# A change to a kernel

A Trainium2 kernel in raw Bass. Each change is traced through the code before it is run; then its result is given, and at the end why.

## The inputs

From the reference program:

~~~python
D_MODEL = 1024
BATCH = 1
SEQ = 256
DEPTH = 2
N_MIXERS = 2
N_A = (DEPTH + 1) // 2
N_B = DEPTH // 2
LRU_WIDTH = D_MODEL
N_LRU_BLOCKS = 4
LRU_BLOCK = LRU_WIDTH // N_LRU_BLOCKS
CONV_WIDTH = 4
LRU_C = 8.0
A_MIN = 0.9
A_MAX = 0.999
HEAD_DIM = 64
N_HEADS = D_MODEL // HEAD_DIM
Q_BLOCK = 128
D_FF = int(math.ceil(8 * D_MODEL / 3 / 256)) * 256
RMS_EPS = 1e-6
DEPTH_2 = 1
MOBA_HEADS = 8
MOBA_HEAD_DIM = 64
MOBA_BLOCK = 256
MOBA_TOPK = 3
MOBA_Q_CHUNK = 64
DIFF_HEADS = 4
DIFF_HEAD_DIM = 64
ATTN_Q_BLOCK = 128
ROPE_THETA = 10000.0
N_GROUPS = 4
EXPERTS_PER_GROUP = 8
N_EXPERTS = N_GROUPS * EXPERTS_PER_GROUP
EXPERT_TOPK = 2
D_EXPERT = 512
NORM_EPS = 1e-6
NEG_INF = -1e30
MOBA_WIDTH = MOBA_HEADS * MOBA_HEAD_DIM
DIFF_QK_WIDTH = DIFF_HEADS * 2 * DIFF_HEAD_DIM
DIFF_V_WIDTH = DIFF_HEADS * 2 * DIFF_HEAD_DIM
_SEGMENTS = (MOBA_WIDTH, MOBA_WIDTH, MOBA_WIDTH, DIFF_QK_WIDTH, DIFF_QK_WIDTH, DIFF_V_WIDTH, D_MODEL, D_MODEL)
IN_WIDTH = sum(_SEGMENTS)
def setup_inputs(seed=0):
    out = dict(first_inputs(seed))
    for name, value in second_inputs(seed + 1).items():
        if name != "x":
            out[name + "_2"] = value
    return out
def setup_inputs(seed=0):
    import zlib
    import numpy as np
    out = dict(_drawn_inputs(seed))
    spreads = {}
    factors = {'lru_gate_b': 8.0,
     'b_ada_2': 3.224,
     'norm1_g_2': 8.0,
     'lambda_q1_2': 8.0,
     'lambda_k1_2': 8.0,
     'lambda_k2_2': 8.0,
     'diff_subln_g_2': 8.0,
     'norm2_g_2': 5.242,
     'b_group_2': 7.684,
     'b_expert_2': 8.0,
     'final_g_2': 2.949}
    for name, (base, spread) in spreads.items():
        noise = np.random.default_rng([zlib.crc32(name.encode()), seed]).standard_normal(out[name].shape)
        drawn = base * np.exp(spread * noise) if base else spread * noise
        out[name] = jnp.asarray(drawn.astype(out[name].dtype))
    for name, factor in factors.items():
        out[name] = (out[name] * factor).astype(out[name].dtype)
    return out
~~~

## The kernel

This version passes the check below. Parts that the changes do not touch are left out, as marked.

~~~python
from contextlib import ExitStack
import numpy as np
import concourse.bass as bass
from concourse import mybir
F32 = mybir.dt.float32
F32R = mybir.dt.float32r
BF16 = mybir.dt.bfloat16
I32 = mybir.dt.int32
ALU = mybir.AluOpType
ACT = mybir.ActivationFunctionType
AX_X = mybir.AxisListType.X
P = 128
SEQ = 256
D = 1024
KC = D // P
TC = SEQ // P
# ... lines 17 to 20 left out
HD = 64
N_EXP, N_GRP, GRP = 32, 4, 8
D_EXP = 512
EC = D_EXP // P
SLOTS = 2 * SEQ
# ... lines 26 to 31 stand in the diff
LAM_INIT = 0.2
HALF = KC // 2
C_ID, C_AFTER, C_BEFORE, C_ONES, C_ROT, C_STICK, C_NEG = 0, 128, 256, 384, 512, 640, 1024
C_IOTA = 1408
C_ROW = C_IOTA + GRP
N_CONST = C_ROW + 1
# ... lines 38 to 43 left out
RING = [n for n in UNITS if not n.startswith("ffn")]
PLACES = 3
UNIT = 4096
FFN_UNIT = 6144
MATRIX = 4096
EXPERT = 3 * MATRIX
EXPERT_SLOTS = 3
# ... lines 51 to 68 left out
SPLIT = ["km", "vm", "qd", "kd", "vd", "gm0", "gm1", "gd0", "gd1", "pm", "pd", "out0", "out1"]
# ... lines 70 to 74 left out
ADA_GROUP = 4
ADA_EARLY = 10
def program(nc, a, mod_dram, out):
    with ExitStack() as ctx:
        def sb(name, shape, dt=F32):
            return ctx.enter_context(nc.sbuf_tensor(name, shape, dt))
        def sem(name):
            return ctx.enter_context(nc.semaphore(name))
        with (nc.sbuf_tensor("parts", [P, EXPERT], F32R) as parts, nc.sbuf_tensor("parts_f", [P, EXPERT], F32R) as parts_f,
              nc.sbuf_tensor("parts_0", [P, UNIT], F32R) as parts_0, nc.sbuf_tensor("parts_1", [P, UNIT], F32R) as parts_1,
              nc.sbuf_tensor("parts_2", [P, UNIT], F32R) as parts_2):
            pass
        wbuf = sb("wbuf", [P, EXPERT_SLOTS * EXPERT])
        ring_f = wbuf[:, 3 * MATRIX:6 * MATRIX]
        ring_a = wbuf[:, 6 * MATRIX:9 * MATRIX]
        xT = sb("xT", [P, KC, SEQ])
        with nc.sbuf_tensor("big_parts", [P, 2048 + 9728], F32R) as big_parts:
            pass
# ... lines 93 to 98 stand in the diff
            pass
        rstd = sb("rstd", [P, SEQ])
        ada = sb("ada", [P, 48])
        gain = sb("gain", [P, 2, KC])
        small = sb("small", [P, 400])
        bias36 = sb("bias36", [P, N_GRP + N_EXP])
        info = sb("info", [1, 3 * N_EXP], I32)
        turned_mod = cols[:, R_CW:R_CW + 2 * KC]
        both_parts = small[:, 324:324 + N_ROUTE]
        before_half, ones_half, mask_half = count_half[:, 0:P], count_half[:, P:2 * P], count_half[:, 2 * P:2 * P + 2 * N_EXP]
        ps = ctx.enter_context(nc.psum_tensor("ps", [P, 8, 512], F32))
        ident = cst[:, C_ID:C_ID + P]
        after = cst[:, C_AFTER:C_AFTER + P]
        before = cst[:, C_BEFORE:C_BEFORE + P]
        ones = cst[:, C_ONES:C_ONES + P]
# ... lines 114 to 119 left out
        def flat(lo, n):
            return big[:, lo:lo + n]
        def fm(lo, k=KC):
# ... lines 123 to 149 left out
        rope = flat(TMP, 512)
        rope_t = flat(TMP + 512, 512)
        rope_u = flat(TMP + 1024, 512)
        ada_place = [wbuf[:, at:at + UNIT].rearrange("p (j f) -> p j f", j=ADA_GROUP) for at in (2 * MATRIX, 3 * MATRIX + FFN_UNIT)]
        c_row = wbuf[:, 6 * MATRIX - D:6 * MATRIX]
# ... lines 155 to 182 stand in the diff
        HI_AT = (FFN_UNIT, 0)
        X_AT = (MATRIX, FFN_UNIT + MATRIX)
        x_part = [parts_f[:, at:at + KC * SEQ].rearrange("p (k t) -> p k t", k=KC) for at in X_AT]
        merged_part = x_part
        qm_part = [region.rearrange("p (k t) -> p k t", k=4) for region in (big_parts[:, WORK:WORK + 1024], parts[:, 2 * MATRIX:2 * MATRIX + 1024])]
        qd_part = [parts[:, at:at + 1024].rearrange("p (k t) -> p k t", k=4) for at in (2 * MATRIX + 1024, 2 * MATRIX + 2048)]
# ... lines 189 to 224 left out
            sem(n) for n in ("osq_done", "osum_done", "oroot_done", "on_ready"))
        gate_done, gate_ev = sem("gate_done"), sem("gate_ev")
        merged_ready = sem("merged_ready")
        mod_stored, mod_turned, route_sum, route_shift = (sem(n) for n in ("mod_stored", "mod_turned", "route_sum", "route_shift"))
        part_done, part_ev, row_sq, half_ms, row_rstd, logit_read, zero_ready, h2_hi, h2_lo = (
# ... lines 230 to 237 stand in the diff
        def steps(name):
            return [sem(f"{name}_first"), sem(f"{name}_more")]
        xw_ready, gu_done, silu_done, hid_done, hidT_pe, hidT_ev, down_done, y_ev, comb_ready = (
            steps(n) for n in ("xw_ready", "gu_done", "silu_done", "hid_done", "hidT_pe", "hidT_ev", "down_done", "y_ev", "comb_ready"))
        more_done = sem("more_done")
        w_hi, w_lo, in_hi, in_lo = (sem(n) for n in ("w_hi", "w_lo", "in_hi", "in_lo"))
        rows_end, rows_kept, gate_in, final_in = (sem(n) for n in ("rows_end", "rows_kept", "gate_in", "final_in"))
# ... lines 245 to 247 left out
        def unit_view(name):
            at = RING.index(name) % PLACES * UNIT
# ... lines 250 to 255 left out
        def unit_parts(name):
            k = 4 if name[0] in "po" else KC
            hi, lo = HI_AT[SPLIT.index(name) % 2], (parts_0, parts_1, parts_2)[RING.index(name) % PLACES]
# ... lines 259 to 319 left out
        gu_place = [wbuf[:, s * EXPERT:s * EXPERT + 2 * MATRIX].rearrange("p (m k f) -> p m k f", m=2, k=KC) for s in range(EXPERT_SLOTS)]
        d_place = [kf(wbuf[:, s * EXPERT + 2 * MATRIX:(s + 1) * EXPERT], EC) for s in range(EXPERT_SLOTS)]
        def window(start, w):
            at = nc.s_assert_within(start + w * WIN, 0, SLOTS, skip_runtime_bounds_check_because="w * WIN is less than the expert's slots, which end by SLOTS, or w is 0")
            return bass.ds(at, WIN)
# ... lines 325 to 329 left out
        def load_gate_up(eng, s, e):
            for m, w in enumerate(("w_gate_2", "w_up_2")):
                eng.dma_start(gu_place[s][:, m], a[w][0, bass.ds(e, 1)].rearrange("e (p k) f -> p (e k) f", k=KC)).then_inc(gu_loaded[s], 16)
        def load_down(eng, s, e):
            eng.dma_start(d_place[s], a["w_down_2"][0, bass.ds(e, 1)].rearrange("e p k f -> p (e k) f")).then_inc(d_loaded[s], 16)
        block = ctx.enter_context(nc.Block())
        @block.sync
        def _(sp):
# ... lines 338 to 373 left out
            sp.dma_start(cst[:, 0:C_ONES], a["constants"][:, 0:C_ONES]).then_inc(const_in, 16)
            sp.dma_start(cst[:, C_ROT:], a["constants"][:, C_ROT:]).then_inc(const_in, 16)
            sp.dma_start(bias36[:], a["rows"][:, 0:N_GRP + N_EXP].to_broadcast([P, N_GRP + N_EXP])).then_inc(lam_in, 16)
            sp.dma_start(small[:, 0:4 * HD], a["rows"][:, N_GRP + N_EXP:].to_broadcast([P, 4 * HD])).then_inc(lam_in, 16)
# ... lines 378 to 390 left out
            load_gate_up(sp, 0, 0)
            sp.wait_ge(h_ready, 4 * KC)
            sp.dma_start(rope, a["rope"]).then_inc(rope_in, 16)
            for name in RING[RING.index("qd"):]:
# ... lines 395 to 404 stand in the diff
                sp.wait_ge(down_done[0], e + 1)
                load_down(sp, s, e + EXPERT_SLOTS)
            sp.wait_ge(mod_stored, 48)
            sp.wait_ge(spread_pe, 2)
            for h in range(2):
                sp.dma_start(gate_tile[h * WIN:(h + 1) * WIN], mod_dram[2:3, h * 512:(h + 1) * 512].to_broadcast([WIN, 512])).then_inc(gate_in, 16)
            sp.wait_ge(info_ready, 1)
# ... lines 412 to 416 left out
            sp.wait_ge(gu_done[0], e + 1)
            for j in range(LAST_PARTS):
                ks = slice(j * KC // LAST_PARTS, (j + 1) * KC // LAST_PARTS)
                for m, w in enumerate(("w_gate_2", "w_up_2")):
                    sp.dma_start(gu_place[s][:, m, ks], a[w][0, e].rearrange("(p k) f -> p k f", k=KC)[:, ks]).then_inc(last_loaded[j], 16)
            sp.wait_ge(down_done[0], e + 1 - EXPERT_SLOTS)
            load_down(sp, s, e)
            sp.wait_ge(gu_done[0], N_EXP + 1)
            sp.dma_start(final_row.rearrange("p h f -> p (h f)"), a["final_row"].to_broadcast([P, D])).then_inc(final_in, 16)
# ... lines 426 to 429 left out
            sp.wait_ge(stored, 16 * 2 * TC)
        @block.gpsimd
        def _(pool):
            wait_used(pool, f"ffn0_{FFN_STEPS - 1}")
            pool.dma_start(c_row, a["c_2"].to_broadcast([P, D])).then_inc(c_in, 16)
# ... lines 435 to 439 left out
            for v, at in enumerate((gain[:, 1], ada[:, 24:32], ada[:, 40:48])):
                pool.dma_start(mod_dram[v].rearrange("(k p) -> p k", p=P), at, allow_slow_non_contiguous=True).then_inc(mod_stored, 16)
            pool.wait_ge(mod_stored, 48)
            pool.dma_start(turned_mod.rearrange("p (v k) -> p v k", v=2), mod_dram[0:2].rearrange("v (p k) -> p v k", k=KC)).then_inc(mod_turned, 16)
            pool.wait_ge(av_done, PAIRS)
# ... lines 445 to 471 stand in the diff
            def link(ins):
                n_chain[0] += 1
                ins.then_inc(act_ch, 1)
                act.wait_ge(act_ch, n_chain[0])
# ... lines 476 to 482 left out
            def norm_root(n):
                act.wait_ge(sum_done, n + 1)
                link(nc.scalar.activation(rstd[:], ps[:, SUM_BANK[n], 0:SEQ], ACT.Ln, scale=1.0 / D, bias=eps_col))
                nc.scalar.activation(rstd[:], rstd[:], ACT.Exp, scale=-0.5).then_inc(root_done, 1)
            def norm_shift(n, shift):
                for k in range(KC):
                    act.wait_ge(h_part, KC * (n - 3) + k + 1)
                    nc.scalar.activation(hT[:, k], hT[:, k], ACT.Identity, bias=ada[:, shift + k:shift + k + 1]).then_inc(h_ready, 1)
            def copy_pair(name, dst, func=ACT.Copy, scale=1.0):
                wait_tile(act, name)
                nc.scalar.activation(dst, bank(name), func, scale=scale).then_inc(evac_sem(name), 1)
# ... lines 494 to 502 left out
            nc.scalar.activation(small[:, 272:280], small[:, 272:280], ACT.Ln, bias=1.0).then_inc(sp8_ready, 1)
            def split_g(slot, loads):
                act.wait_ge(fi_loaded[slot], 32 * loads)
                nc.scalar.activation(fg_part[0], ffn_views(slot)[0], ACT.Copy).then_inc(fg_hi, 1)
            def split_u(slot):
                nc.scalar.activation(fu_part[0], ffn_views(slot)[1], ACT.Copy).then_inc(fu_hi, 1)
# ... lines 509 to 543 left out
            for hf in range(2):
                act.wait_ge(tanh_kept, hf + 1)
                half = tb[:, HALF * hf:HALF * hf + HALF]
                nc.scalar.activation(half, half, ACT.Sqrt).then_inc(mult_done, 1)
            def ffn_norm(n, layer):
                norm_square(n)
                norm_root(n)
                for k in range(KC):
                    act.wait_ge(h_part, KC * layer + k + 1)
                    nc.scalar.activation(h_part_of[0][:, k], hT[:, k], ACT.Copy).then_inc(fh_hi, 1)
# ... lines 554 to 639 left out
            for b in range(4):
                nc.scalar.activation(x_part[0][:, 2 * b:2 * b + 2], hT[:, 2 * b:2 * b + 2], ACT.Copy).then_inc(fh_hi, 1)
# ... lines 642 to 665 left out
            def pt_copy(u):
# ... lines 667 to 669 left out
                nc.scalar.activation(ptb[u % 2], ps[:, 2 + u % 2, 0:384], ACT.Copy).then_inc(pt_evac, 1)
            def av_copy(c):
                act.wait_ge(av_done, c + 1)
                nc.scalar.activation((qm_part[0] if c < 4 else qd)[:, c % 4], ps[:, 6 + c % 2, 0:256], ACT.Copy).then_inc(av_evac, 1)
            def gate(c):
                act.wait_ge(gate_done, c + 1)
                nc.scalar.activation((gm if c < 4 else gd)[:, 2 * (c % 4):2 * (c % 4) + 2], ps[:, c % 2, :], ACT.Tanh, scale=0.5).then_inc(gate_ev, 1)
# ... lines 677 to 698 left out
            nc.scalar.activation(sums, sums, ACT.Exp, scale=-0.5).then_inc(oroot_done, 1)
            for i in range(2):
                act.wait_ge(on_ready, i + 1)
                nc.scalar.activation(qd_part[0][:, 2 * i:2 * i + 2], qd[:, 2 * i:2 * i + 2], ACT.Copy).then_inc(in_hi, 1)
            hi_unit("out0")
            for i in range(4):
                act.wait_ge(merged_ready, i + 1)
                nc.scalar.activation(merged_part[0][:, 2 * i:2 * i + 2], gm[:, 2 * i:2 * i + 2], ACT.Copy).then_inc(in_hi, 1)
            hi_unit("out1")
            order = (0, 2, 1, 3)
            for i, q in enumerate(order):
                act.wait_ge(htok_pe, i + 1)
# ... lines 711 to 714 left out
            act.wait_ge(row_sq, 4)
            for c in range(TC):
                ins = nc.scalar.activation(small[:, 294 + c:295 + c], small[:, 289 + 2 * c:290 + 2 * c], ACT.Ln, scale=1.0 / D, bias=small[:, 292 + c:293 + c])
            link(ins)
            nc.scalar.activation(small[:, 294:296], small[:, 294:296], ACT.Exp, scale=-0.5).then_inc(row_rstd, 1)
# ... lines 720 to 727 stand in the diff
                                           bias=small[:, 96 + c:97 + c], accum_out=small[:, 110 + c:111 + c])
            ins.then_inc(gexp_done, 1)
            for q in range(4):
# ... lines 731 to 751 stand in the diff
                    act.wait_ge(more_done, before_more + w + 1)
                act_window(0, e)
            act.add_instruction(mybir.InstLoadActFuncSet(name=nc.get_next_instruction_name(), act_func_set_id=EXP_LN_TABLE, ins=[], outs=[]))
            for c in range(TC):
# ... lines 756 to 762 left out
                nc.scalar.activation(small[:, 294 + c:295 + c], small[:, 294 + c:295 + c], ACT.Exp, scale=-0.5).then_inc(fin_rstd, 1)
        @block.vector
        def _(dve):
            n_chain = [0]
            def link(ins):
                n_chain[0] += 1
                ins.then_inc(dve_ch, 1)
                dve.wait_ge(dve_ch, n_chain[0])
# ... lines 771 to 779 left out
            nc.vector.memset(ones, 1.0).then_inc(ones_ready, 1)
# ... lines 781 to 798 left out
            def subtract(lo, whole, hi, hi_sem, count, done):
                dve.wait_ge(hi_sem, count)
                nc.vector.tensor_tensor(lo, whole, hi.bitcast(F32), ALU.subtract).then_inc(done, 1)
# ... lines 802 to 888 left out
            def lo_half(name, i):
                hi, lo = (halves(v)[i] for v in unit_parts(name))
# ... lines 891 to 923 left out
            def ada_product(u, j):
                w, at = ada_place[u % 2][:, j], ADA_GROUP * u + j
# ... lines 926 to 1055 left out
            for i in range(4):
# ... lines 1057 to 1059 left out
                nc.vector.scalar_tensor_tensor(out=g2, in0=g2, scalar=1.0, in1=bank(f"ym{i}").rearrange("p (k t) -> p k t", k=2), op0=ALU.add, op1=ALU.mult).then_inc(evac_sem(f"ym{i}"), 1)
# ... lines 1061 to 1066 left out
            for i in range(4):
# ... lines 1068 to 1071 left out
                nc.vector.scalar_tensor_tensor(out=g2, in0=g2, scalar=1.0, in1=bank(f"yd{i}").rearrange("p (k t) -> p k t", k=2), op0=ALU.add, op1=ALU.mult).then_inc(evac_sem(f"yd{i}"), 1)
                wait_evac(dve, f"yd{i}")
                nc.vector.tensor_tensor(gm[:, 2 * i:2 * i + 2], gm[:, 2 * i:2 * i + 2], g2, ALU.add).then_inc(merged_ready, 1)
# ... lines 1075 to 1087 left out
            def sm(lo, n=1):
                return small[:, lo:lo + n]
# ... lines 1090 to 1095 left out
            for h in range(2):
                rows = slice(h * WIN, (h + 1) * WIN)
# ... lines 1098 to 1100 left out
            V.memset(zero_half, 0.0).then_inc(zero_ready, 1)
            dve.wait_ge(row_sq, 2)
            V.tensor_scalar(sm(292, 2), sm(288, 4).rearrange("p (c h) -> p h c", c=TC)[:, 0], 1.0 / D, EPS, ALU.mult, ALU.add).then_inc(half_ms, 1)
            dve.wait_ge(part_done, 1)
            V.tensor_copy(part_logits, ps[:, 4, 0:SEQ]).then_inc(part_ev, 1)
# ... lines 1106 to 1114 left out
            V.tensor_scalar(sm(96, 2), sm(GMAX, 2), -1.0, None, ALU.mult).then_inc(gmax_done, 1)
# ... lines 1116 to 1133 left out
            V.tensor_tensor(sm(112, 2), sm(T2, 2), sm(118, 2), ALU.subtract).then_inc(m2_ready, 1)
            first_max(own, GRP, T2, own, 116)
            for lo, chosen in ((O1, first), (O2, own)):
                ins = V.tensor_tensor(spread_out(lo), chosen.unsqueeze(2).to_broadcast([P, TC, N_GRP, GRP]), group_of, ALU.mult)
            link(ins)
            V.tensor_tensor(mask_half, sm(O1, 64), sm(O2, 64), ALU.add).then_inc(mask_ready, 1)
# ... lines 1140 to 1157 stand in the diff
            link(V.reciprocal(sm(154, 2), sm(154, 2)))
            link(V.tensor_tensor(sm(156, 2), sm(154, 2), sm(114, 2), ALU.mult))
            for i, lo in enumerate((384, 386, 154, 156)):
                for c in range(TC):
                    ins = V.tensor_scalar(spread[:, i // 2, (i % 2) * SEQ + c * P:(i % 2) * SEQ + (c + 1) * P], ident, sm(lo + c), None, ALU.mult)
            ins.then_inc(spread_ready, 1)
            link(V.tensor_tensor(sm(32, 32), sm(32, 32), sm(START, 32), ALU.subtract))
# ... lines 1165 to 1177 stand in the diff
            link(ins)
# ... lines 1179 to 1190 stand in the diff
                    ins = V.scalar_tensor_tensor(out=(comb, comb_t)[i][q], in0=slot_bc[:, i * SEQ:(i + 1) * SEQ], scalar=row_slot[:, bass.ds(at, 1)],
                                                 in1=weight_bc[:, i * SEQ:(i + 1) * SEQ], op0=ALU.is_equal, op1=ALU.mult)
                ins.then_inc(comb_ready[q], 1)
                dve.wait_ge(comb_ready[q], 2 * count + (1 if q else 2))
# ... lines 1195 to 1201 stand in the diff
                    dve.wait_ge(more_done, before_more + w + 1)
                dve_window(0, e, e)
            def add_rows(c, hf):
                at = x_tok[:, c, hf * 512:(hf + 1) * 512]
                V.tensor_tensor(at, ps[:, 4 + 2 * c + hf, :], at, ALU.add).then_inc(fin_add, 1)
            def half_mean(c):
                dve.wait_ge(fin_sq, 2 * c + 1)
                V.tensor_scalar(small[:, 292 + c:293 + c], small[:, 288 + 2 * c:289 + 2 * c], 1.0 / D, EPS, ALU.mult, ALU.add).then_inc(fin_half, 1)
# ... lines 1210 to 1218 left out
            for c in range(TC):
                dve.wait_ge(fin_rstd, c + 1)
                dve.wait_ge(fin_add, 2 * TC)
                for hf in range(2):
                    at = (slice(None), c, slice(hf * 512, (hf + 1) * 512))
                    V.scalar_tensor_tensor(out=otok[at], in0=x_tok[at], scalar=small[:, 294 + c:295 + c], in1=final_row[:, hf], op0=ALU.mult, op1=ALU.mult).then_inc(fin_ev, 1)
        @block.tensor
        def _(pe):
            mm = nc.tensor.matmul
# ... lines 1228 to 1307 left out
            def ffn(layer):
                base = layer * FFN_STEPS
                def half(w, b, wait_rows):
# ... lines 1311 to 1355 left out
            def scores(c):
# ... lines 1357 to 1362 left out
                for lo, hi, ks, q0 in ((0, 256, 0, 0), (256, 384, P, P)):
                    for h in range(2):
                        rows = slice(h * HD, (h + 1) * HD)
# ... lines 1366 to 1441 left out
            def pair_scores(c):
# ... lines 1443 to 1445 left out
                for h in range(2):
                    rows = slice(h * HD, (h + 1) * HD)
                    mm(ps[:, 4 + h, 0:128], q[rows, c4, 0:P], k[rows, c4, 0:P], start=True, stop=True)
                for h in range(2):
                    rows = slice(h * HD, (h + 1) * HD)
# ... lines 1451 to 1519 left out
            for i in range(4):
                if i == 2:
                    pe.wait_ge(route_sum, 1)
                    mm(ps[:, 7, 0:N_ROUTE], ones, small[:, 160:160 + N_ROUTE], start=True, stop=True).then_inc(route_shift, 1)
# ... lines 1524 to 1530 left out
            for b in range(4):
# ... lines 1532 to 1536 left out
                for c in range(TC):
                    for k in range(2 * b, 2 * b + 2):
                        ins = nc.tensor.transpose(ps[:, 2 * c + k // 4, (k % 4) * P:(k % 4 + 1) * P], xT[:, k, c * P:(c + 1) * P], ident)
                    if b % 2 == 1:
                        ins.then_inc(htok_pe, 1)
            pe.wait_ge(part_ev, 1)
            for c in range(TC):
# ... lines 1544 to 1581 stand in the diff
                        rows = slice(h * WIN, (h + 1) * WIN)
                        ins = mm(ps[:, 4 + 2 * c + h, :], comb[q][rows, c * P:(c + 1) * P], yE[q][rows, :], start=False, stop=stop, skip_group_check=True)
                    if stop:
                        ins.then_inc(y2_done, 1)
# ... lines 1586 to 1605 stand in the diff
                for i, j in enumerate((0, 1, 0, 1)):
                    for h in range(2):
                        ins = mm(ps[h * WIN:(h + 1) * WIN, 2, :], hidT[:, j, (i // 2) * WIN:(i // 2 + 1) * WIN], d_place[s][:, i, h * 512:(h + 1) * 512],
                                 start=(i == 0), stop=(i == EC - 1))
                ins.then_inc(down_done[q], 1)
            def expert(e, s, loads):
                def combine_previous():
                    pe.wait_ge(y_ev[0], e + 1)
                    pe.wait_ge(comb_ready[0], 2 * e + 1)
                    combine(0)
                n_more, before_more = more_windows(pe, e)
                with pe.If(n_more > 0), pe.Fori(0, n_more) as w:
                    pe.wait_ge(y_ev[0], e + 1)
                    pe_window(1, before_more + w, s, loads, lambda: None)
                    pe.wait_ge(y_ev[1], before_more + w + 1)
                    pe.wait_ge(comb_ready[1], 2 * (before_more + w) + 2)
# ... lines 1622 to 1632 stand in the diff
def constant_arrays():
    i = np.arange(P)
    table = np.zeros((P, N_CONST), np.float32)
    table[:, C_ID:C_ID + P] = np.eye(P)
    table[:, C_AFTER:C_AFTER + P] = np.where(i[:, None] >= i[None, :], -1.0, 0.0)
    table[:, C_BEFORE:C_BEFORE + P] = i[:, None] < i[None, :]
    table[:, C_ONES:C_ONES + P] = 1.0
    half = HD // 2
# ... lines 1641 to 1655 left out
    slots = np.broadcast_to(np.arange(SLOTS, dtype=np.float32), (P, SLOTS)).copy()
# ... lines 1657 to 1690 left out
~~~

## The check

Each version is built for the chip and then run in the instruction-level simulator with its race detector on. The run must end, and the outputs must be finite and agree with the reference within bounds. A version can fail by a data race, a semaphore race, a deadlock, NaN or inf, wrong values, a read of memory that it has not written, or a refusal by the build. The simulator fills memory that was never written with NaN and refuses most reads of bytes that still belong to an earlier tile.

## Change 1, to the kernel above

~~~diff
--- before.py
+++ after.py
@@ -26,6 +26,7 @@
 SC = SLOTS // P
 WIN = 64
 SLOT_PAD = SLOTS + WIN
+FIRST = 256
 EPS = 1e-6
 SCALE = HD ** -0.5
 NEG = -1e30
@@ -93,6 +94,8 @@
         with nc.sbuf_tensor("big_half", [P, 2 * (2048 + 9728)], BF16) as big_half:
             pass
         big = sb("big", [P, 2048 + 9728])
+        with nc.sbuf_tensor("cst_parts", [P, N_CONST], F32R) as cst_parts:
+            pass
         cst = sb("cst", [P, N_CONST])
         cols = sb("cols", [P, N_ROWS_A + N_ROWS_B])
         with nc.sbuf_tensor("rstd_half", [P, 2 * SEQ], BF16) as count_half:
@@ -155,28 +158,32 @@
         pbuf = [flat(TMP + 384 * i, 384) for i in range(2)]
         ptb = [flat(TMP + 768 + 384 * i, 384) for i in range(2)]
         h2tok = flat(2048, 2048).rearrange("p (c f) -> p c f", c=TC)
-        h2_part = [big_parts[:, lo:lo + 2048].rearrange("p (c f) -> p c f", c=TC) for lo in (0, 2048)]
-        pick = big_parts[:, 4096:5120].rearrange("p (c s) -> p c s", c=TC)
+        h2_low = big_parts[:, 2048:4096].rearrange("p (c f) -> p c f", c=TC)
+        h2_high = big_parts[:, 5120:5120 + KC * SLOT_PAD].rearrange("p (k s) -> p k s", k=KC)[:, :, FIRST:FIRST + TC * P]
+        pick = [region.rearrange("p (c s) -> p c s", c=TC) for region in (big_parts[:, 4096:4608], cst_parts[:, C_STICK:C_STICK + 512])]
         x_tok = xT.rearrange("p k t -> p (k t)").rearrange("p (c f) -> p c f", c=TC)
         def turned_at(rows, q):
             return rows[:, q // 2].rearrange("t (k p) -> t p k", k=KC)[:, (q % 2) * (P // 2):(q % 2 + 1) * (P // 2)]
+        def high_at(q):
+            return h2_high[:, :, q // 2 * P:(q // 2 + 1) * P].rearrange("t k p -> t p k")[:, (q % 2) * (P // 2):(q % 2 + 1) * (P // 2)]
         gate_tile = flat(10752, 512)
         final_row = wbuf[:, 2 * EXPERT:2 * EXPERT + D].rearrange("p (h f) -> p h f", h=2)
-        part_logits = flat(9728, SEQ)
+        part_logits = flat(5120, SEQ)
         zero_half = big_half[:, 2 * 10752:2 * 10752 + 512]
-        slot_no = flat(5120, SLOTS)
-        pick_t = flat(5632, SLOTS)
+        slot_no = flat(9728, SLOTS)
+        pick_t = flat(10240, FIRST)
         xs = flat(5120, KC * SLOT_PAD).rearrange("p (k s) -> p k s", k=KC)
         spread = flat(10752, 1024).rearrange("p (j t) -> p j t", j=2)
         slot_bc, weight_bc = flat(9728, 512), flat(10240, 512)
         xw = [flat(2048 + i * KC * WIN, KC * WIN).rearrange("p (k s) -> p k s", k=KC) for i in range(EXPERT_SLOTS)]
-        xw_more = flat(3584, KC * WIN).rearrange("p (k s) -> p k s", k=KC)
+        xw_more = flat(11264, KC * WIN).rearrange("p (k s) -> p k s", k=KC)
         silE, hidE = flat(4096, 256), flat(4352, 256)
+        first_silE, first_hidE = rstd[:], cst[:, C_STICK + 512:C_STICK + 768]
         hidT = flat(4608, 2 * P).rearrange("p (j s) -> p j s", j=2)
         yE = [flat(512 * q, 512) for q in range(2)]
         comb = [flat(1024 + 256 * q, SEQ) for q in range(2)]
         comb_t = [flat(1536 + 256 * q, SEQ) for q in range(2)]
-        row_slot, row_slot_t = flat(4864, SEQ // WIN * N_EXP), flat(1536, SEQ // WIN * N_EXP)
+        row_slot, row_slot_t = flat(4864, SEQ // WIN * N_EXP), flat(4608, SEQ // WIN * N_EXP)
         otok = flat(2048, 2048).rearrange("p (c f) -> p c f", c=TC)
         h2tok_square = flat(5120, 2048).rearrange("p (i f) -> p i f", i=4)
         w_route, route_t = (flat(TMP + 512 * i, KC * WIN).rearrange("p (k n) -> p k n", k=KC) for i in range(2))
@@ -230,8 +237,8 @@
             sem(n) for n in ("part_done", "part_ev", "row_sq", "half_ms", "row_rstd", "logit_read", "zero_ready", "h2_hi", "h2_lo"))
         logit_done, gexp_done, gmax_done, e2_done, m2_ready, mask_ready, pos_done = (
             sem(n) for n in ("logit_done", "gexp_done", "gmax_done", "e2_done", "m2_ready", "mask_ready", "pos_done"))
-        htok_pe, htok_ev, pick_ready, spread_ready, gather_pe, gather_ev, spread_pe, spread_ev = (
-            sem(n) for n in ("htok_pe", "htok_ev", "pick_ready", "spread_ready", "gather_pe", "gather_ev", "spread_pe", "spread_ev"))
+        htok_pe, first_gu, pick_ready, spread_ready, gather_pe, gather_ev, spread_pe, spread_ev = (
+            sem(n) for n in ("htok_pe", "first_gu", "pick_ready", "spread_ready", "gather_pe", "gather_ev", "spread_pe", "spread_ev"))
         info_ready = sem("info_ready")
         gu_loaded = [sem(f"gu_loaded{i}") for i in range(EXPERT_SLOTS)]
         d_loaded = [sem(f"d_loaded{i}") for i in range(EXPERT_SLOTS)]
@@ -395,10 +402,11 @@
                 load_unit(name)
             wait_used(sp, "pd")
             load_down(sp, 0, 0)
+            load_down(sp, 2, 2)
             wait_used(sp, "out1")
-            for e in range(1, EXPERT_SLOTS):
-                load_gate_up(sp, e, e)
-                load_down(sp, e, e)
+            load_gate_up(sp, 1, 1)
+            load_down(sp, 1, 1)
+            load_gate_up(sp, 2, 2)
             def load_next(e, s):
                 sp.wait_ge(gu_done[0], e + 1 + EXPERT_SLOTS)
                 load_gate_up(sp, s, e + EXPERT_SLOTS)
@@ -445,27 +453,30 @@
             pool.dma_start(w_route, a["w_route"].rearrange("p (k n) -> p k n", k=KC)).then_inc(route_in, 16)
             pool.wait_ge(x_ready, 4 * 6)
             pool.dma_start(slot_no, a["slot_numbers"]).then_inc(slotno_in, 16)
-            for i, q in enumerate((0, 2, 1, 3)):
-                pool.wait_ge(h2_hi, i + 1)
-                nc.gpsimd.tensor_tensor(turned_at(h2_part[1], q), turned_at(h2tok, q), turned_at(h2_part[0], q).bitcast(F32), ALU.subtract).then_inc(h2_lo, 1)
             pool.wait_ge(info_ready, 1)
+            n_more = pool.value_load(info[0:1, N_EXP:N_EXP + 1], min_val=0, max_val=SEQ // WIN - 1)
+            with pool.If(n_more > 0), pool.Fori(0, n_more) as w:
+                pool.wait_ge(gather_ev, KC)
+                pool.wait_ge(spread_pe, 2)
+                nc.gpsimd.tensor_copy(xw_more, xs[:, :, window(0, w + 1)]).then_inc(xw_ready[1], 1)
+                pool.wait_ge(more_done, w + 1)
+            pool.wait_ge(info_ready, 2)
             def expert(e, s):
                 start = start_of(pool, e)
                 n_more, before_more = more_windows(pool, e)
                 with pool.If(n_more > 0), pool.Fori(0, n_more) as w:
-                    pool.wait_ge(gather_ev, KC)
+                    pool.wait_ge(gather_ev, 2 * KC)
                     pool.wait_ge(rows_end, 1)
                     nc.gpsimd.tensor_copy(xw_more, xs[:, :, window(start, w + 1)]).then_inc(xw_ready[1], 1)
                     pool.wait_ge(more_done, before_more + w + 1)
-                pool.wait_ge(gather_ev, KC)
+                pool.wait_ge(gather_ev, 2 * KC)
                 pool.wait_ge(rows_end, 1)
                 pool.wait_ge(gu_done[0], e + 1)
                 nc.gpsimd.tensor_copy(xw[s], xs[:, :, window(start, 0)]).then_inc(xw_ready[0], 1)
-            with pool.Fori(0, N_EXP // EXPERT_SLOTS) as j:
-                for s in range(EXPERT_SLOTS):
-                    expert(EXPERT_SLOTS * j + s, s)
-            for e in range(N_EXP - N_EXP % EXPERT_SLOTS, N_EXP):
-                expert(e, e % EXPERT_SLOTS)
+            with pool.Fori(0, (N_EXP - 2) // EXPERT_SLOTS) as j:
+                for i in range(1, EXPERT_SLOTS + 1):
+                    expert(EXPERT_SLOTS * j + i, i % EXPERT_SLOTS)
+            expert(N_EXP - 1, (N_EXP - 1) % EXPERT_SLOTS)
         @block.scalar
         def _(act):
             n_chain = [0]
@@ -720,8 +731,7 @@
             act.wait_ge(row_rstd, 1)
             for i, q in enumerate(order):
                 rows, scale = ps[:, q, :].rearrange("t (p k) -> t p k", k=KC), small[:, 294 + q // 2:295 + q // 2]
-                nc.scalar.activation(turned_at(h2tok, q), rows, ACT.Identity, scale=scale)
-                nc.scalar.activation(turned_at(h2_part[0], q), rows, ACT.Identity, scale=scale).then_inc(h2_hi, 1)
+                nc.scalar.activation(high_at(q), rows, ACT.Identity, scale=scale).then_inc(h2_hi, 1)
             for c in range(TC):
                 act.wait_ge(gmax_done, 1)
                 ins = nc.scalar.activation(small[:, 100 + 4 * c:104 + 4 * c], small[:, 36 * c:36 * c + 4], ACT.Exp,
@@ -731,21 +741,32 @@
                 nc.scalar.activation(x_tok[:, q // 2, (q % 2) * 512:(q % 2 + 1) * 512], ps[:, q, :], ACT.Copy).then_inc(rows_kept, 1)
             act.wait_ge(m2_ready, 1)
             nc.scalar.activation(small[:, 114:116], small[:, 112:114], ACT.Exp).then_inc(e2_done, 1)
+            nc.scalar.activation(small[:, 388:389], ones[:, 0:1], ACT.Silu)
             act.wait_ge(mod_turned, 16)
-            for k in range(KC):
-                act.wait_ge(gather_pe, k + 1)
-                nc.scalar.activation(xs[:, k, 0:SLOTS], ps[:, k % 4, :], ACT.Identity, scale=turned_mod[:, k:k + 1],
-                                     bias=turned_mod[:, KC + k:KC + k + 1]).then_inc(gather_ev, 1)
+            def gathered(half):
+                for k in range(KC):
+                    n, b = KC * half + k, (4 + k // 2, (3, 1, 2, 0)[k // 2])[half]
+                    act.wait_ge(gather_pe, n + 1)
+                    nc.scalar.activation(xs[:, k, half * FIRST:(half + 1) * FIRST], ps[:, b, k % 2 * 256:(k % 2 + 1) * 256], ACT.Identity,
+                                         scale=turned_mod[:, k:k + 1], bias=turned_mod[:, KC + k:KC + k + 1]).then_inc(gather_ev, 1)
+            gathered(0)
+            act.wait_ge(first_gu, 1)
+            nc.scalar.activation(first_silE, ps[:, 0, 0:256], ACT.Silu).then_inc(silu_done[0], 1)
             act.wait_ge(spread_pe, 1)
-            nc.scalar.activation(slot_bc, ps[:, 0, :], ACT.Identity, bias=1.0).then_inc(spread_ev, 1)
+            nc.scalar.activation(slot_bc, ps[:, 1, :], ACT.Identity, bias=1.0).then_inc(spread_ev, 1)
             act.wait_ge(spread_pe, 2)
-            nc.scalar.activation(weight_bc, ps[:, 1, :], ACT.Copy).then_inc(spread_ev, 1)
-            act.wait_ge(info_ready, 1)
+            nc.scalar.activation(weight_bc, ps[:, 2, :], ACT.Copy).then_inc(spread_ev, 1)
             def act_window(q, count):
                 act.wait_ge(gu_done[q], count + (1 if q else 1 + EXPERT_SLOTS))
                 nc.scalar.activation(silE, ps[:, 0, 0:256], ACT.Silu).then_inc(silu_done[q], 1)
-            nc.scalar.activation(small[:, 388:389], ones[:, 0:1], ACT.Silu)
-            with act.Fori(0, N_EXP) as e:
+            act.wait_ge(info_ready, 1)
+            n_more = act.value_load(info[0:1, N_EXP:N_EXP + 1], min_val=0, max_val=SEQ // WIN - 1)
+            with act.If(n_more > 0), act.Fori(0, n_more) as w:
+                act_window(1, w)
+                act.wait_ge(more_done, w + 1)
+            gathered(1)
+            act.wait_ge(info_ready, 2)
+            with act.Fori(1, N_EXP) as e:
                 n_more, before_more = more_windows(act, e)
                 with act.If(n_more > 0), act.Fori(0, n_more) as w:
                     act_window(1, before_more + w)
@@ -1140,18 +1161,27 @@
             dve.wait_ge(gexp_done, 1)
             dve.wait_ge(pos_done, 1)
             START = 0
-            link(V.tensor_tensor_scan(sm(32, 32), cst[:, C_ONES:C_ONES + 32], ps[:, 0, 64:96], 0.0, ALU.mult, ALU.add))
-            link(V.tensor_tensor(sm(START, 32), sm(32, 32), ps[:, 0, 64:96], ALU.subtract))
+            at = ps[:, 5, :]
+            link(V.tensor_tensor_scan(sm(32, 32), cst[:, C_ONES:C_ONES + 32], at[:, 64:96], 0.0, ALU.mult, ALU.add))
+            link(V.tensor_tensor(sm(START, 32), sm(32, 32), at[:, 64:96], ALU.subtract))
             places = by_chunk(320, N_EXP)
-            link(V.tensor_tensor(places, ps[:, 0, 0:64].rearrange("p (c n) -> p c n", c=TC), sm(START, 32).unsqueeze(1).to_broadcast([P, TC, N_EXP]), ALU.add))
+            link(V.tensor_tensor(places, at[:, 0:64].rearrange("p (c n) -> p c n", c=TC), sm(START, 32).unsqueeze(1).to_broadcast([P, TC, N_EXP]), ALU.add))
             chosen = sm(O1, 128).rearrange("p (o n) -> p o n", o=2)
             link(V.tensor_tensor(chosen, chosen, sm(320, 64).unsqueeze(1).to_broadcast([P, 2, 64]), ALU.mult))
             link(V.reduce_sum(sm(384, 4), sm(O1, 128).rearrange("p (o n) -> p o n", o=4), AX_X))
             dve.wait_ge(slotno_in, 16)
-            for c in range(TC):
-                link(V.tensor_scalar(pick_t, slot_no, sm(384 + c), None, ALU.is_equal))
-                V.scalar_tensor_tensor(out=pick[:, c], in0=slot_no, scalar=sm(386 + c), in1=pick_t, op0=ALU.is_equal, op1=ALU.add).then_inc(pick_ready, 1)
-                dve.wait_ge(pick_ready, c + 1)
+            def pick_half(half):
+                for c in range(TC):
+                    slots = slot_no[:, half * FIRST:(half + 1) * FIRST]
+                    link(V.tensor_scalar(pick_t, slots, sm(384 + c), None, ALU.is_equal))
+                    V.scalar_tensor_tensor(out=pick[half][:, c], in0=slots, scalar=sm(386 + c), in1=pick_t, op0=ALU.is_equal, op1=ALU.add).then_inc(pick_ready, 1)
+                    dve.wait_ge(pick_ready, TC * half + c + 1)
+            pick_half(0)
+            for q in range(4):
+                c = q // 2
+                dve.wait_ge(h2_hi, (1, 3, 2, 4)[q])
+                V.scalar_tensor_tensor(out=turned_at(h2_low, q), in0=ps[:, q, :].rearrange("t (p k) -> t p k", k=KC), scalar=small[:, 294 + c:295 + c],
+                                       in1=high_at(q).bitcast(F32), op0=ALU.mult, op1=ALU.subtract).then_inc(h2_lo, 1)
             dve.wait_ge(e2_done, 1)
             link(V.tensor_scalar(sm(154, 2), sm(114, 2), 1.0, None, ALU.add))
             link(V.tensor_tensor(sm(154, 2), sm(154, 2), sm(110, 2), ALU.mult))
@@ -1165,13 +1195,12 @@
             link(V.tensor_scalar(sm(96, 32), sm(32, 32), float(WIN), None, ALU.is_gt))
             for w in range(2, SEQ // WIN):
                 link(V.scalar_tensor_tensor(out=sm(96, 32), in0=sm(32, 32), scalar=float(w * WIN), in1=sm(96, 32), op0=ALU.is_gt, op1=ALU.add))
+            V.tensor_copy(info[:, 32:64], small[0:1, 96:128]).then_inc(info_ready, 1)
+            pick_half(1)
             link(V.tensor_tensor_scan(sm(128, 32), cst[:, C_ONES:C_ONES + 32], sm(96, 32), 0.0, ALU.mult, ALU.add))
             link(V.tensor_tensor(sm(128, 32), sm(128, 32), sm(96, 32), ALU.subtract))
             V.tensor_copy(info[:, 0:32], small[0:1, 0:32])
-            V.tensor_copy(info[:, 32:64], small[0:1, 96:128])
             V.tensor_copy(info[:, 64:96], small[0:1, 128:160]).then_inc(info_ready, 1)
-            dve.wait_ge(gather_pe, KC)
-            V.memset(xs[:, :, SLOTS:], 0.0).then_inc(rows_end, 1)
             for w in range(SEQ // WIN):
                 V.tensor_scalar(row_slot_t[:, w * N_EXP:(w + 1) * N_EXP], sm(START, 32), row_no, float(w * WIN + 1), ALU.add, ALU.add)
                 ins = V.tensor_scalar(sm(160 + w * N_EXP, 32), sm(32, 32), float(-w * WIN), row_no, ALU.add, ALU.is_gt)
@@ -1179,12 +1208,8 @@
             link(V.tensor_tensor(row_slot, row_slot_t, sm(160, 128), ALU.mult))
             V.memset(yE[0], 0.0).then_inc(y_ev[0], 1)
             V.memset(comb[0], 0.0).then_inc(comb_ready[0], 1)
-            dve.wait_ge(info_ready, 1)
-            dve.wait_ge(spread_ev, 2)
-            dve.wait_ge(gate_in, 32)
-            def dve_window(q, count, at):
-                dve.wait_ge(silu_done[q], count + 1)
-                V.tensor_tensor(hidE, silE, ps[:, 0, 256:512], ALU.mult).then_inc(hid_done[q], 1)
+            V.memset(xs[:, :, SLOTS:], 0.0).then_inc(rows_end, 1)
+            def rest_of_window(q, count, at):
                 dve.wait_ge(hidT_pe[q], count + 1)
                 V.tensor_copy(hidT, ps[:, 1, 0:2 * P].rearrange("p (j s) -> p j s", j=2)).then_inc(hidT_ev[q], 1)
                 for i in range(2):
@@ -1195,7 +1220,21 @@
                 V.tensor_tensor(comb[q], comb[q], comb_t[q], ALU.add).then_inc(comb_ready[q], 1)
                 dve.wait_ge(down_done[q], count + 1)
                 V.tensor_tensor(yE[q], ps[:, 2, :], gate_tile, ALU.mult).then_inc(y_ev[q], 1)
-            with dve.Fori(0, N_EXP) as e:
+            def dve_window(q, count, at):
+                dve.wait_ge(silu_done[q], count + 1)
+                V.tensor_tensor(hidE, silE, ps[:, 0, 256:512], ALU.mult).then_inc(hid_done[q], 1)
+                rest_of_window(q, count, at)
+            dve.wait_ge(silu_done[0], 1)
+            V.tensor_tensor(first_hidE, first_silE, ps[:, 0, 256:512], ALU.mult).then_inc(hid_done[0], 1)
+            dve.wait_ge(spread_ev, 2)
+            dve.wait_ge(gate_in, 32)
+            dve.wait_ge(info_ready, 2)
+            n_more = dve.value_load(info[0:1, N_EXP:N_EXP + 1], min_val=0, max_val=SEQ // WIN - 1)
+            with dve.If(n_more > 0), dve.Fori(0, n_more) as w:
+                dve_window(1, w, nc.s_assert_within((w + 1) * N_EXP, 0, SEQ // WIN * N_EXP - 1, skip_runtime_bounds_check_because="w + 1 is less than the windows of a whole sequence"))
+                dve.wait_ge(more_done, w + 1)
+            rest_of_window(0, 0, 0)
+            with dve.Fori(1, N_EXP) as e:
                 n_more, before_more = more_windows(dve, e)
                 with dve.If(n_more > 0), dve.Fori(0, n_more) as w:
                     dve_window(1, before_more + w, nc.s_assert_within(e + (w + 1) * N_EXP, 0, SEQ // WIN * N_EXP - 1, skip_runtime_bounds_check_because="w + 1 is less than the windows of a whole sequence"))
@@ -1544,38 +1583,46 @@
                 ins = mm(ps[:, 5, N_ROUTE * c:N_ROUTE * (c + 1)], part_logits[:, c * P:(c + 1) * P], both_parts, start=True, stop=True)
             ins.then_inc(logit_done, 1)
             pe.wait_ge(logit_read, 1)
-            pe.wait_ge(zero_ready, 1)
-            for b in range(4, 8):
-                mm(ps[:, b, :], zero_half[:, 0:P], zero_half, start=True, stop=False, skip_group_check=True)
-            pe.wait_ge(rows_kept, 4)
             pe.wait_ge(mask_ready, 1)
-            at, m0, m1 = ps[:, 0, :], mask_half[:, 0:N_EXP], mask_half[:, N_EXP:]
+            at, m0, m1 = ps[:, 5, :], mask_half[:, 0:N_EXP], mask_half[:, N_EXP:]
             mm(at[:, 0:64], before_half, mask_half, start=True, stop=False, skip_group_check=True)
             mm(at[:, 32:64], ones_half, m0, start=False, stop=True, skip_group_check=True)
             mm(at[:, 64:96], ones_half, m0, start=False, stop=False, skip_group_check=True)
             mm(at[:, 64:96], ones_half, m1, start=False, stop=True, skip_group_check=True).then_inc(pos_done, 1)
-            def gather(k, c):
-                for i, part in enumerate(h2_part):
-                    ins = mm(ps[:, k % 4, :], part[:, c, k * P:(k + 1) * P], pick[:, c], start=(c == 0 and i == 0), stop=(c == TC - 1 and i == 1))
+            def rows_high(k, c):
+                return h2_high[:, k, c * P:(c + 1) * P]
+            def rows_low(k, c):
+                return h2_low[:, c, k * P:(k + 1) * P]
+            def first_half(k):
+                return ps[:, 4 + k // 2, k % 2 * 256:(k % 2 + 1) * 256]
+            pe.wait_ge(h2_hi, 4)
+            for c in range(TC):
+                pe.wait_ge(pick_ready, c + 1)
+                for k in range(KC):
+                    mm(first_half(k), rows_high(k, c), pick[0][:, c], start=(c == 0 and k % 2 == 0), stop=False, skip_group_check=True)
+            for c in range(TC):
+                pe.wait_ge(h2_lo, 2 * c + 2)
+                for k in range(KC):
+                    ins = mm(first_half(k), rows_low(k, c), pick[0][:, c], start=False, stop=(c == TC - 1), skip_group_check=True)
+                    if c == TC - 1:
+                        ins.then_inc(gather_pe, 1)
+            def gate_up_product(k, rows, s):
+                for h in range(2):
+                    at = ps[h * WIN:(h + 1) * WIN, 0, :].rearrange("p (m f) -> p m f", m=2)
+                    ins = mm(at, rows, gu_place[s][:, :, k, h * 256:(h + 1) * 256], start=(k == 0), stop=(k == KC - 1))
                 return ins
-            pe.wait_ge(h2_lo, 4)
-            pe.wait_ge(pick_ready, 1)
-            for k in range(4):
-                gather(k, 0)
-            pe.wait_ge(pick_ready, 2)
-            for k in range(4):
-                gather(k, 1).then_inc(gather_pe, 1)
-            for k in range(4, KC):
-                pe.wait_ge(gather_ev, k - 3)
-                gather(k, 0)
-                gather(k, 1).then_inc(gather_pe, 1)
+            pe.wait_ge(rows_kept, 4)
+            pe.wait_ge(gu_loaded[0], 32)
+            for k in range(KC):
+                pe.wait_ge(gather_ev, k + 1)
+                ins = gate_up_product(k, xs[:, k, 0:WIN], 0)
+            ins.then_inc(first_gu, 1)
             pe.wait_ge(spread_ready, 1)
             for q in range(2):
-                pe.wait_ge(gather_ev, 5 + q)
-                mm(ps[:, q, :], ones, spread[:, q], start=True, stop=True).then_inc(spread_pe, 1)
-            pe.wait_ge(gather_ev, KC)
-            pe.wait_ge(spread_ev, 2)
-            pe.wait_ge(info_ready, 1)
+                mm(ps[:, 1 + q, :], ones, spread[:, q], start=True, stop=True).then_inc(spread_pe, 1)
+            pe.wait_ge(zero_ready, 1)
+            for b in range(4, 8):
+                mm(ps[:, b, :], zero_half[:, 0:P], zero_half, start=True, stop=False, skip_group_check=True)
             def combine(q, stop=False):
                 for c in range(TC):
                     for h in range(2):
@@ -1586,20 +1633,20 @@
                 return ins
             def pe_window(q, count, s, loads, between):
                 x = xw_more if q else xw[s]
-                pe.wait_ge(xw_ready[q], count + 1)
+                pe.wait_ge(xw_ready[q], count + (1 if q else 0))
                 if loads is not None:
                     pe.wait_ge(gu_loaded[s], 32 * loads)
                 for k in range(KC):
                     if loads is None and k * LAST_PARTS % KC == 0:
                         pe.wait_ge(last_loaded[k * LAST_PARTS // KC], 32)
-                    for h in range(2):
-                        at = ps[h * WIN:(h + 1) * WIN, 0, :].rearrange("p (m f) -> p m f", m=2)
-                        ins = mm(at, x[:, k], gu_place[s][:, :, k, h * 256:(h + 1) * 256], start=(k == 0), stop=(k == KC - 1))
+                    ins = gate_up_product(k, x[:, k], s)
                 ins.then_inc(gu_done[q], 1)
                 between()
+                down_part(q, count, s, loads, hidE)
+            def down_part(q, count, s, loads, hidden):
                 pe.wait_ge(hid_done[q], count + 1)
                 for j in range(2):
-                    ins = nc.tensor.transpose(ps[:, 1, j * P:(j + 1) * P], hidE[:, j * P:(j + 1) * P], ident)
+                    ins = nc.tensor.transpose(ps[:, 1, j * P:(j + 1) * P], hidden[:, j * P:(j + 1) * P], ident)
                 ins.then_inc(hidT_pe[q], 1)
                 pe.wait_ge(d_loaded[s], 16 * (N_EXP // EXPERT_SLOTS + 1 if loads is None else loads))
                 pe.wait_ge(hidT_ev[q], count + 1)
@@ -1622,11 +1669,34 @@
                     combine(1).then_inc(more_done, 1)
                 pe_window(0, e, s, loads, combine_previous)
             nc.tensor.nop().then_inc(gu_done[0], EXPERT_SLOTS)
-            with pe.Fori(0, N_EXP // EXPERT_SLOTS) as j:
-                for s in range(EXPERT_SLOTS):
-                    expert(EXPERT_SLOTS * j + s, s, j + 1)
-            for e in range(N_EXP - N_EXP % EXPERT_SLOTS, N_EXP):
-                expert(e, e % EXPERT_SLOTS, e // EXPERT_SLOTS + 1 if e < N_EXP - 1 else None)
+            pe.wait_ge(info_ready, 1)
+            n_more = pe.value_load(info[0:1, N_EXP:N_EXP + 1], min_val=0, max_val=SEQ // WIN - 1)
+            with pe.If(n_more > 0), pe.Fori(0, n_more) as w:
+                pe.wait_ge(hid_done[0], 1)
+                pe.wait_ge(spread_ev, 2)
+                pe.wait_ge(y_ev[0], 1)
+                pe_window(1, w, 0, 1, lambda: None)
+                pe.wait_ge(y_ev[1], w + 1)
+                pe.wait_ge(comb_ready[1], 2 * w + 2)
+                combine(1).then_inc(more_done, 1)
+            nc.tensor.nop().then_inc(gu_done[0], 1)
+            pe.wait_ge(pick_ready, 2 * TC)
+            for k in range(KC):
+                if k == 2:
+                    pe.wait_ge(spread_ev, 2)
+                if k == 6:
+                    pe.wait_ge(hid_done[0], 1)
+                b = (3, 1, 2, 0)[k // 2]
+                for i, (rows, c) in enumerate(((rows_high, 0), (rows_high, 1), (rows_low, 0), (rows_low, 1))):
+                    ins = mm(ps[:, b, k % 2 * 256:(k % 2 + 1) * 256], rows(k, c), pick[1][:, c], start=(i == 0), stop=(i == 3))
+                ins.then_inc(gather_pe, 1)
+            pe.wait_ge(gather_ev, 2 * KC)
+            down_part(0, 0, 0, 1, first_hidE)
+            pe.wait_ge(info_ready, 2)
+            with pe.Fori(0, (N_EXP - 2) // EXPERT_SLOTS) as j:
+                for i in range(1, EXPERT_SLOTS + 1):
+                    expert(EXPERT_SLOTS * j + i, i % EXPERT_SLOTS, j + i // EXPERT_SLOTS + 1)
+            expert(N_EXP - 1, (N_EXP - 1) % EXPERT_SLOTS, None)
             pe.wait_ge(y_ev[0], N_EXP + 1)
             pe.wait_ge(comb_ready[0], 2 * N_EXP + 1)
             combine(0, stop=True)
~~~

### Trace

1. The diff, in order.
 - `FIRST = 256`, and `cst_parts`, an F32R view made just before `cst`.
 - `big` layout: `h2_low` 2048..4096. `h2_high` is slots 256..511 of each `xs` row. `pick[0]` is 4096..4608; `pick[1]` is `cst` 640..1152. `part_logits` moves to 5120, `slot_no` to 9728, `pick_t` to 10240, `xw_more` to 11264, `row_slot_t` to 4608. `first_silE` is `rstd` and `first_hidE` is `cst` 1152..1408.
 - Semaphores: `htok_ev` is replaced by `first_gu`.
 - SP: `load_down(2)` is earlier, and the loads for slots 1 and 2 are unrolled.
 - Pool: the subtraction leaves, expert 0's further windows are added, and the loop starts at 1.
 - ACT: one write per `high_at(q)`, `gathered(0)` and `gathered(1)`, a first Silu, and the spread evacuations move to banks 1 and 2.
 - DVE: counts in bank 5, `pick_half`, the low part, `info_ready` in two steps, expert 0 handled separately.
 - PE: the gather is split, expert 0's gate/up runs early, the zero matmuls move after the spread matmuls, and the loop is shifted.

2. `h2_high` inside `xs`. The span is 5120 + 8*576 = 9728. `gathered(0)` writes slots 0..255 and the high rows sit in 256..511, so they are disjoint. In the second half, ACT overwrites row k after `gather_pe` reaches 8+k+1. PE increments that on the last of k's four matmuls, so all reads of row k are over. This closes.

3. Expert 0's further windows. `max_val` is 3, so `window(0, w + 1)` ends by 4*64 = 256 = FIRST. Only first-half slots are read, and `gather_ev >= 8` covers them. `xw_more` at 11264..11776 is the second half of `spread`; Pool waits `spread_pe >= 2`, so that closes too.

4. `h2_low` order. ACT goes 0, 2, 1, 3, and the DVE waits `(1, 3, 2, 4)[q]` match that. PE takes `h2_lo` at 2 for c=0 and 4 for c=1, which matches q order. Bank 0 is reused by gate/up only after `h2_lo >= 4` and `rows_kept >= 4`. DVE has one PSUM tensor input and one SBUF input, which is legal.

5. First-half accumulation. Banks 4..7 hold two k each, with `start` only on the even k of c=0. The Trainium skill's PSUM page says that a first matmul clears the bits over the whole bank, and that a later one without it overwrites where the bit is clear. The odd k therefore overwrites on its first matmul, then adds. Bank 5 held the counts; DVE reads them before `pick_ready` 1, for which PE waits. This closes.

6. `gu_done[0]` counts. The nops give 3, then 1, so 4 before expert 1. `act_window(0, e)` at e=1 waits for 1+1+3 = 5, which is expert 1's increment. Pool's `gu_done[0] >= e + 1` at e=1 is 2. `xw_ready[0]` at e=1 needs count 1, which is Pool's first increment. The loop runs 10*3 = 30 experts, 1..30, then 31. The counts agree.

7. Can `slot_bc` overwrite `slot_no` early? `slot_no` is now 9728..10240 and `slot_bc` is the same range. DVE issues `ins.then_inc(spread_ready, 1)`, then the window counts, `info_ready`, and only then `pick_half(1)`, which reads `slot_no[:, 256:512]`. ACT writes `slot_bc` after `act.wait_ge(spread_pe, 1)`. PE's spread matmul waits only `spread_ready >= 1`, and its earlier `pick_ready` waits stop at 2. No wait on ACT's path covers `pick_half(1)`; PE's `pick_ready >= 2 * TC` comes after the spread matmuls.
 The read and the write are thus unordered. `weight_bc` at 10240..10752 stands the same way against `pick_t` at 10240..10496, which `pick_half(1)` writes and reads. DVE may well be early in time, but no semaphore says so. This is a race by ordering.

8. The moved zero matmuls. `zero_half = big_half[:, 2 * 10752:2 * 10752 + 512]` is fp32 columns 10752..11008. `spread = flat(10752, 1024)` begins on the same bytes, and `gate_tile = flat(10752, 512)` does as well. The one printed memset of `zero_half`, with `zero_ready`, precedes `row_sq`.
 The old PE read it before `mask_ready`'s count matmuls, hence before DVE wrote `spread`. The new PE issues `mm(ps[:, b, :], zero_half[:, 0:P], zero_half, ...)` after the two spread matmuls, which waited `spread_ready`. By then `spread[:, 0, 0:256]` holds `ident` times the first slot numbers, so the operands are no longer zero.
 For p < 64, the high bf16 half of the slot value lies at column 2p+1. The product puts about slot squared at (2p+1, 2p+1), and a further product at column 256+2p+1, in each of banks 4..7. Those seeds are what `combine` accumulates onto.

9. Who else writes those bytes? SP waits `mod_stored >= 48` and `spread_pe >= 2`, then its DMA writes `gate_tile[h * WIN:(h + 1) * WIN]` at 10752..11264. `spread_pe` 2 comes from the second spread matmul, before the four zero matmuls read `zero_half`. Nothing PE increments after those reads gates this DMA, so the DMA write and the PE reads of 10752..11008 are unordered as well. This is a second race, on every run.

10. Remaining places. `first_hidE` in `cst` 1152..1408 and `pick[1]` in 640..1152 stay below `C_IOTA` 1408. The earlier readers of these tables are left out. `row_slot_t` at 4608..4736 is read into `row_slot` before DVE's own `hidT` write in the same queue, with `link` between. Second-half banks 3, 1, 2, 0 wait `spread_ev` 2 at k=2 and `hid_done` at k=6, which frees banks 1, 2 and 0.

11. Weighing. Three unordered pairs follow from the printed waits: `slot_bc` against `slot_no`, `weight_bc` against `pick_t`, and `gate_tile`'s DMA against the zero matmuls. The stale `zero_half` is a fault on every schedule too. The race detector works during the run and likely meets the unordered accesses earlier. Forecast: a data race, with wrong values as the runner-up.

Verdict before the run: it fails with a data race (chance of passing: 3 in 100).

### Result

The version failed with a data race.

~~~text
PsumBankConflict: PSUM bank conflict (core 0): DVE READ(ps) and the earlier Activation READ(ps) both use PSUM bank 0, partitions 0-31, and nothing orders them: the earlier instruction is Activation instruction #365 and engine DVE is only synchronized with Activation instructions through #364.
Prior Instruction I-1428 : ACT Activation out=[dt.float32@xT_set:[[2048, 128], [1, 512]]] in=[dt.float32@ps_set:[[4096, 128], [1, 512]], 0, 1, 0] func=ActivationFunctionType.Copy  update:S[rows_kept]++1
Current Instruction I-2586 : DVE TensorScalarPtr wait:S[h2_hi]>=1 out=[dt.float32r@big_parts_set+2048:[[11776, 128], [1, 64], [128, 8]]] in=[dt.float32@ps_set:[[4096, 128], [1, 512]], dt.float32@small_set+294:[[400, 128], [1, 1]], dt.float32@big_parts_set+5376:[[11776, 128], [1, 64], [576, 8]]] op0=AluOpType.mult reverse0=False op1=AluOpType.subtract reverse1=False apply_transpose=False is_tensor_scalar_addr=False is_scalar_tensor_tensor=True is_tensor_tensor_scan=False negate_second_output=False  update:S[h2_lo]++1
~~~

## Trying a fix

I-2586, DVE's q = 0 low-part read of `ps` bank 0, waits only `h2_hi` 1. ACT's later bank-0 copy I-1428 increments `rows_kept`, for which DVE never waits: it is synchronized through ACT #364, and the copy is #365. Moving the subtraction to `in0=ps[:, q, :]` set this off. DVE needs `rows_kept` q + 1; ACT's copies need nothing later from DVE.

The same slip stands in `gathered`: ACT reads one k while PE writes its pair's other half in the same bank. Both counts are needed.

Steps 7 to 9 hold: `slot_bc` and `weight_bc` need `pick_ready` 4, and `zero_half` needs bytes outside `spread` and `gate_tile`. By itself the nop before the second gather does not signal that expert 0's first gate and up products are complete, so as a precaution a matmul is to carry its increment.

~~~diff
--- before.py
+++ after.py
@@ -170,5 +170,5 @@
         final_row = wbuf[:, 2 * EXPERT:2 * EXPERT + D].rearrange("p (h f) -> p h f", h=2)
         part_logits = flat(5120, SEQ)
-        zero_half = big_half[:, 2 * 10752:2 * 10752 + 512]
+        zero_half = big_half[:, 2 * 1536:2 * 1536 + 512]
         slot_no = flat(9728, SLOTS)
         pick_t = flat(10240, FIRST)
@@ -747,5 +747,5 @@
                 for k in range(KC):
                     n, b = KC * half + k, (4 + k // 2, (3, 1, 2, 0)[k // 2])[half]
-                    act.wait_ge(gather_pe, n + 1)
+                    act.wait_ge(gather_pe, n // 2 * 2 + 2)
                     nc.scalar.activation(xs[:, k, half * FIRST:(half + 1) * FIRST], ps[:, b, k % 2 * 256:(k % 2 + 1) * 256], ACT.Identity,
                                          scale=turned_mod[:, k:k + 1], bias=turned_mod[:, KC + k:KC + k + 1]).then_inc(gather_ev, 1)
@@ -754,4 +754,5 @@
             nc.scalar.activation(first_silE, ps[:, 0, 0:256], ACT.Silu).then_inc(silu_done[0], 1)
             act.wait_ge(spread_pe, 1)
+            act.wait_ge(pick_ready, 2 * TC)
             nc.scalar.activation(slot_bc, ps[:, 1, :], ACT.Identity, bias=1.0).then_inc(spread_ev, 1)
             act.wait_ge(spread_pe, 2)
@@ -1120,5 +1121,4 @@
             V.tensor_copy(before_half, before)
             V.tensor_copy(ones_half, ones)
-            V.memset(zero_half, 0.0).then_inc(zero_ready, 1)
             dve.wait_ge(row_sq, 2)
             V.tensor_scalar(sm(292, 2), sm(288, 4).rearrange("p (c h) -> p h c", c=TC)[:, 0], 1.0 / D, EPS, ALU.mult, ALU.add).then_inc(half_ms, 1)
@@ -1161,4 +1161,5 @@
             dve.wait_ge(gexp_done, 1)
             dve.wait_ge(pos_done, 1)
+            V.memset(zero_half, 0.0).then_inc(zero_ready, 1)
             START = 0
             at = ps[:, 5, :]
@@ -1181,4 +1182,5 @@
                 c = q // 2
                 dve.wait_ge(h2_hi, (1, 3, 2, 4)[q])
+                dve.wait_ge(rows_kept, q + 1)
                 V.scalar_tensor_tensor(out=turned_at(h2_low, q), in0=ps[:, q, :].rearrange("t (p k) -> t p k", k=KC), scalar=small[:, 294 + c:295 + c],
                                        in1=high_at(q).bitcast(F32), op0=ALU.mult, op1=ALU.subtract).then_inc(h2_lo, 1)
@@ -1680,5 +1682,4 @@
                 pe.wait_ge(comb_ready[1], 2 * w + 2)
                 combine(1).then_inc(more_done, 1)
-            nc.tensor.nop().then_inc(gu_done[0], 1)
             pe.wait_ge(pick_ready, 2 * TC)
             for k in range(KC):
@@ -1690,4 +1691,6 @@
                 for i, (rows, c) in enumerate(((rows_high, 0), (rows_high, 1), (rows_low, 0), (rows_low, 1))):
                     ins = mm(ps[:, b, k % 2 * 256:(k % 2 + 1) * 256], rows(k, c), pick[1][:, c], start=(i == 0), stop=(i == 3))
+                    if k == 0 and i == 0:
+                        ins.then_inc(gu_done[0], 1)
                 ins.then_inc(gather_pe, 1)
             pe.wait_ge(gather_ev, 2 * KC)
~~~

Each bank of 0 to 3 now passes from ACT to DVE, and each gather bank is read only when both its halves are written. Columns 1536 to 1792 stay free until `comb_t`, written after `hidT_pe`, and the later memset follows `gexp_done` and `pos_done`. No added wait looks circular, and `gu_done[0]` still reaches 4 before expert 1. The main risk is a further unordered pair that the early stop hid, perhaps in expert 0's windows or a left-out line. Chance of passing: 72 in 100.

The patched version passed the check.

The run confirms that the reported conflict is gone and that the version passes; the patched version was not run on a chip. The patch cures the fault. It gives up overlap: the low part of bank q follows its copy, and the load of expert 3's gate and up weights follows the second gather's first matmul. The pair wait, the `pick_ready` wait, the `zero_half` move and the nop's replacement had no run alone, so none is proven. The nop's replacement may not be needed: in the printed code SP waits for `spread_pe` 2, which follows expert 0's first gate and up products in PE's order, and expert 0's further windows end in waits before the nop. The calls of `load_next` are left out, so this rests on where they stand.

## Why change 1 failed

The deciding rule is that two engines' reads of one bank and quadrant conflict when nothing orders them. The Trainium skill's PSUM page measured ScalarE read against VectorE read as `PSUM_COLLISION` with wrong data. A chip is harmed whenever the two overlap; how often they would here is not run.

Before the change Pool subtracted from SBUF (`h2tok`), and DVE's count reads of bank 0 followed `pos_done`, whose matmuls waited for `rows_kept` 4.

The trace in hindsight. The right outcome was reached without the reported cause: steps 7 to 9 named other faults, which hold, and step 4 looked at the reported read but weighed only `h2_hi` order, PE's reuse and operand legality. Step 11 is incomplete: "Three unordered pairs follow from the printed waits" omits ACT against DVE on banks 0 to 3, and ACT's read of an even k in `gathered` against PE's write of k+1 in the same bank.

The patched version has none of those named: `act.wait_ge(pick_ready, 2 * TC)` covers step 7, `zero_half` at float column 1536 leaves `spread` and `gate_tile` (steps 8 and 9), and `n // 2 * 2 + 2` waits for the bank's second product. No run isolates these; the reported message came first.

To carry over. When a change makes an engine read a PSUM bank directly, list every other engine's access to that bank and quadrant, reads included, and find the wait that orders each one before or after the new read.
